# A change to a kernel

A Trainium2 kernel in Tile. Each change is traced through the code before it is run; then its result is given, and at the end why.

## The inputs

From the reference program:

~~~python
D_MODEL = 1024
BATCH = 1
SEQ = 512
DEPTH = 2
RET_WIDTH = D_MODEL // 2
RET_HEAD_DIM = 64
RET_HEADS = RET_WIDTH // RET_HEAD_DIM
DIFF_WIDTH = D_MODEL - RET_WIDTH
DIFF_HEAD_DIM = 64
DIFF_V_DIM = 2 * DIFF_HEAD_DIM
DIFF_HEADS = DIFF_WIDTH // DIFF_V_DIM
MIX_WIDTH = RET_WIDTH + DIFF_WIDTH
D_IN_PROJ = 4 * RET_WIDTH + 3 * DIFF_WIDTH
D_FF = -(-8 * D_MODEL // (3 * 256)) * 256
CHUNK = 128
Q_BLOCK = 128
EPS = 1e-6
CTX_LEN = 256
GRID_W = 64
N_MIXERS = 3
HEAD_DIM = 64
N_HEADS = D_MODEL // HEAD_DIM
N_KV_HEADS = max(1, N_HEADS // 4)
NA_WIN_H = 8
NA_WIN_W = 16
NA_QCOLS = 16
NA_KCOLS = NA_QCOLS + NA_WIN_W
SWA_RADIUS = 128
ROPE_THETA = 10000.0
D_FF_2 = ((8 * D_MODEL // 3 + 127) // 128) * 128
CONV_W = 3
RMS_EPS = 1e-6
NEG_INF = -1e30
N_LAYERS_NA = (DEPTH + N_MIXERS - 1) // N_MIXERS
N_LAYERS_SWA = (DEPTH + N_MIXERS - 2) // N_MIXERS
N_LAYERS_GA = (DEPTH + N_MIXERS - 3) // N_MIXERS
_drawn_inputs = setup_inputs
def setup_inputs(seed=0):
    out = dict(first_inputs(seed))
    for name, value in second_inputs(seed + 1).items():
        if name != "x":
            out[name + "_2"] = value
    return out
def setup_inputs(seed=0):
    import zlib
    import numpy as np
    out = dict(_drawn_inputs(seed))
    spreads = {}
    factors = {'ret_norm_g': 4.442,
     'dq_norm_g': 4.166,
     'dk_norm_g': 4.032,
     'lambda_q1': 2.861,
     'diff_norm_g': 3.921,
     'ffn_norm_g': 2.939,
     'ctx_2': 3.268,
     'b_mod_2': 3.475,
     'g_attn_2': 8.0,
     'g_ffn_2': 8.0,
     'na_g_q_2': 8.0,
     'na_g_k_2': 8.0,
     'na_rpb_2': 8.0,
     'swa_g_q_2': 8.0,
     'swa_g_k_2': 21.518,
     'swa_sink_2': 8.0,
     'ffn_conv_b_2': 8.0}
    for name, (base, spread) in spreads.items():
        noise = np.random.default_rng([zlib.crc32(name.encode()), seed]).standard_normal(out[name].shape)
        drawn = base * np.exp(spread * noise) if base else spread * noise
        out[name] = jnp.asarray(drawn.astype(out[name].dtype))
    for name, factor in factors.items():
        out[name] = (out[name] * factor).astype(out[name].dtype)
    return out
~~~

## The kernel

This version passes the check below. Parts that the changes do not touch are left out, as marked.

~~~python
import itertools
import math
from contextlib import ExitStack
import numpy as np
import concourse.bass as bass
import concourse.tile as tile
from concourse import mybir
from concourse.masks import make_identity
F32 = mybir.dt.float32
F32R = mybir.dt.float32r
AF = mybir.ActivationFunctionType
ALU = mybir.AluOpType
AX = mybir.AxisListType
PSUM = bass.MemoryType.PSUM
DRAM = bass.MemoryType.DRAM
P = 128
D = 1024
S = 512
NCTX = 256
NT = S // P
KD = D // P
DFF = 2816
NFF = DFF // P
NU = DFF // 256
EPS = 1e-6
BIG = 1e30
SW = 896
COLS = [("attn_norm_g", 16), ("ffn_norm_g", 16), ("g_attn", 16), ("g_ffn", 16), ("ret_g", 2), ("dq_g", 2),
        ("dk_g", 2), ("df_g", 2), ("na_gq", 1), ("na_gk", 1), ("c2", 16), ("conv_w", 2 * 3 * 44), ("conv_b", 2 * 44)]
ROWS = [("decay_f", 16), ("decay_b", 16), ("lam", 2 * 4 * 64), ("sink", 16), ("swa_gq", 64), ("swa_gk", 64)]
def offsets(parts):
    o, at = {}, 0
    for n, w in parts:
        o[n] = at
        at += w
    return o, at
CO, NCOL = offsets(COLS)
RO, NROW = offsets(ROWS)
TURNS = ("mm", "at", "mm", "at", "mm", "po")
NAS = (3, 3, 3, 3, 3, 3)
FS = (2, 1, 3, 2)
SWS = 0.75
A1P, BB, NMM, NAT, KB, NPT = 6, 6, 3, 2, 4, 3
GROUPS = [range(0, 2), range(2, 5), range(5, 8), range(8, 11)]
RAWB, WB, HB, DUPB, GRP = 3, 4, 7, 1, 3
PB, PTB, QQB, LA, NLA, LA1, LA2, NPB, QB = 8, 3, 8, 1, 1, 1, 2, 4, 4
class Act:
    def __init__(self):
        self.x, self.c = {}, {}
    def at(self, k, t0, n):
        t, o = (self.x, t0) if t0 < S else (self.c, t0 - S)
        h, l = t[k // 2]
        return h[:, k % 2, o:o + n], l[:, k % 2, o:o + n]
class Late:
    def __init__(self, n):
        self.n, self.q = n, []
    def __call__(self, f):
        self.q.append(f)
        if len(self.q) > self.n:
            self.q.pop(0)()
    def flush(self):
        while self.q:
            self.q.pop(0)()
class Fill:
    def __init__(self):
        self.q, self.credit, self.got = [], 0, {}
    def add(self, name, gen):
        self.q.append((name, gen))
    def one(self):
        w = next(self.q[0][1], None)
        if w is None:
            self.q.pop(0)
            return 0
        return w
    def step(self, n):
        self.credit += n
        while self.q and self.credit > 0:
            self.credit -= self.one()
    def need(self, name):
        while any(n == name for n, _ in self.q):
            self.one()
        return self.got.get(name)
class Kern:
    def __init__(self, tc, A, out, upto=None):
        self.tc, self.nc, self.A, self.out, self.upto = tc, tc.nc, A, out, upto
        self.n = 0
        self.back = iter(())
    def nm(self, s):
        self.n += 1
        return f"{s}_{self.n}"
    def t(self, pool, shape, tag, dt=F32, bufs=None):
        kw = {} if bufs is None else {"bufs": bufs}
        return pool.tile(shape, dt, tag=tag, name=self.nm(tag), **kw)
    def pool(self, es, name, bufs=2, side="left"):
        return es.enter_context(self.tc.tile_pool(name=self.nm(name), bufs=bufs, side=side, reuse_waits="tile"))
    def psum(self, es, name, bufs):
        return es.enter_context(self.tc.tile_pool(name=self.nm(name), bufs=bufs, space=PSUM, reuse_waits="tile"))
    def open_psum(self):
        self.pes = ExitStack()
        self.banks = {n: self.psum(self.pes, n, b) for n, b in (("mm", NMM), ("at", NAT), ("tp", 2), ("po", 1))}
        self.tpp = self.banks["tp"]
        self.turn = 0
    def bank(self, name):
        return self.t(self.banks[name], [P, 512], name)
    def alloc(self):
        self.turn += 1
        return self.bank(TURNS[self.turn % len(TURNS)])
    def col(self, name, i):
        o = CO[name] + i
        return self.cols[:, o:o + 1]
    def new_pairs(self, act, pairs, ctx):
        for p in pairs:
            act.x[p] = (self.t(self.H, [P, 2, S], "h", F32R), self.t(self.H, [P, 2, S], "l", F32R))
            if ctx:
                act.c[p] = (self.t(self.HC, [P, 2, NCTX], "hc", F32R), self.t(self.HC, [P, 2, NCTX], "lc", F32R))
    def load_w(self, parts, nk, n, pool=None, bufs=WB):
        nc = self.nc
        if isinstance(parts, tuple):
            return parts
        next(self.back, None)
        raw = self.t(self.wp, [P, 1024], "raw", bufs=RAWB)
        wh, wl = (self.t(pool or self.wp, [P, 1024], x, F32R, bufs=bufs) for x in ("wh", "wl"))
        rv = raw[:, :nk * n].rearrange("p (k n) -> p k n", k=nk)
        for p0, pn, c0, cn, src in parts:
            nc.sync.dma_start(rv[p0:p0 + pn, :, c0:c0 + cn], src)
        nc.scalar.copy(wh[:, :nk * n], raw[:, :nk * n])
# ... lines 127 to 129 left out
    def wparts(self, w, r0, nk, cols):
        parts, o = [], 0
        for c0, n in cols:
            parts.append((0, P, o, n, w[r0:r0 + nk * P, c0:c0 + n].rearrange("(k p) n -> p k n", p=P)))
            o += n
        return parts
    def wsrcs(self, w, cols, nk, ks=range(KD)):
        ks = list(ks)
        return [(ks[i:i + nk], self.wparts(w, ks[i] * P, nk, cols)) for i in range(0, len(ks), nk)]
    def early(self, srcs, n, pool=None, count=1):
        return [(ks, self.load_w(parts, len(ks), n, pool, count if pool else WB) if i < count else parts) for i, (ks, parts) in enumerate(srcs)]
    def mm3(self, ps, a, b, start, stop):
        mm = self.nc.tensor.matmul
        mm(ps, lhsT=a[0], rhs=b[0], start=start, stop=False)
        mm(ps, lhsT=a[0], rhs=b[1], start=False, stop=False)
        mm(ps, lhsT=a[1], rhs=b[0], start=False, stop=stop)
    def gemm_t(self, *a, **kw):
        for _ in self.gemm_t_steps(*a, **kw):
            pass
    def gemm_t_steps(self, act, srcs, n, groups, evac, alloc, pre=None):
        subs = [None] * len(srcs)
        nk = sum(len(ks) for ks, _ in srcs)
        for grp in groups:
            pss = [alloc() for _ in grp]
            cnt = 0
            for si, (ks, parts) in enumerate(srcs):
                if subs[si] is None:
                    subs[si] = self.load_w(parts, len(ks), n)
                    if pre and si == len(srcs) - 1:
                        pre()
                wh, wl = subs[si]
                for gi, i in enumerate(grp):
                    for kk, k in enumerate(ks):
                        self.mm3(pss[gi][:, :n], act.at(k, i * P, P), (wh[:, kk, :], wl[:, kk, :]), cnt + kk == 0, cnt + kk == nk - 1)
                    if si == len(srcs) - 1:
                        evac(i, pss[gi])
                    yield len(ks) * n / 1024
                cnt += len(ks)
    def gemm_f(self, *a, **kw):
        for _ in self.gemm_f_steps(*a, **kw):
            pass
    def gemm_f_steps(self, act, srcs, nf, ranges, evac, alloc, outer=False):
        subs = [None] * len(srcs)
        nk = sum(len(ks) for ks, _ in srcs)
        pss = {}
        for rs in ([[r] for r in ranges] if outer else [ranges]):
            for f in range(nf):
                for r in rs:
                    pss[f, r] = alloc()
            cnt = 0
            for si, (ks, parts) in enumerate(srcs):
                if subs[si] is None:
                    subs[si] = self.load_w(parts, len(ks), nf * P)
                wh, wl = subs[si]
                for f in range(nf):
                    for kk, k in enumerate(ks):
                        w = (wh[:, kk, f * P:(f + 1) * P], wl[:, kk, f * P:(f + 1) * P])
                        for r in rs:
                            self.mm3(pss[f, r][:, :r[1]], w, act.at(k, *r), cnt + kk == 0, cnt + kk == nk - 1)
                    if si == len(srcs) - 1 and rs[-1] == ranges[-1]:
                        evac(f, [(*r, pss[f, r]) for r in sorted(ranges)])
                    yield len(ks) * sum(r[1] for r in rs) / 1024
                cnt += len(ks)
    def pow_rstd(self, dst, v):
        self.nc.gpsimd.tensor_tensor(dst, v, self.mhalf[:, :v.shape[-1]], op=ALU.pow)
    def rstd(self, ss, width, pool):
        nc = self.nc
        v, r = self.t(pool, [P, 8], "rs_v", bufs=4), self.t(pool, [P, 8], "rs_r", bufs=4)
        n = ss.shape[-1]
        nc.vector.tensor_scalar(v[:, :n], ss, 1.0 / width, EPS, op0=ALU.mult, op1=ALU.add)
        self.pow_rstd(r[:, :n], v[:, :n])
        return r[:, :n]
    class Norm:
        def __init__(self, K, act, pool, tpp, nt, gain, shift=None):
            self.K, self.act, self.pool, self.tpp, self.nt, self.gain, self.shift = K, act, pool, tpp, nt, gain, shift
            self.ss = {}
            self.late = Late(NLA)
        def half(self, i, hf, xt):
            K, nc = self.K, self.K.nc
            if i not in self.ss:
                self.ss[i] = K.t(self.pool, [P, 2], "nss", bufs=6)
            jk = K.t(self.pool, [P, 512], "njk", bufs=1)
            nc.scalar.activation(jk, xt[:, 512 * hf:512 * hf + 512], AF.Square, accum_out=self.ss[i][:, hf:hf + 1])
            if hf == 1:
                self.tile(i, xt)
        def tile(self, i, xt):
# ... lines 216 to 224 left out
            self.nt -= 1
            if not self.nt:
                self.late.flush()
        def turn(self, i, xn):
# ... lines 229 to 231 left out
            for hb in range(2):
                ps = K.t(self.tpp, [P, 512], "tp")
                for k in range(4):
                    nc.tensor.transpose(ps[:, k * P:(k + 1) * P], xn[:, (4 * hb + k) * P:(4 * hb + k + 1) * P], K.ident)
                nv = K.t(pool, [P, 4, P], "nv", bufs=3)
                if s is not None and hb == 1:
                    for k in range(4):
                        nc.scalar.activation(nv[:, k, :], ps[:, k * P:(k + 1) * P], AF.Identity, bias=s[:, 4 + k:5 + k], scale=g[:, 4 + k:5 + k])
                else:
                    bc = lambda t: t[:, 4 * hb:4 * hb + 4].unsqueeze(2).to_broadcast([P, 4, P])
                    nc.vector.tensor_tensor(nv, ps.rearrange("p (k t) -> p k t", k=4), bc(g), op=ALU.mult)
                    if s is not None:
                        nc.vector.tensor_tensor(nv, nv, bc(s), op=ALU.add)
                for q in range(2):
# ... lines 246 to 249 left out
    def split(self, hl, v, engine):
        self.nc.scalar.copy(hl[0], v)
        engine.tensor_tensor(hl[1], v, hl[0].bitcast(F32), op=ALU.subtract)
    def split_gain(self, hl, ps, g):
        self.nc.scalar.mul(hl[0], ps, g)
        self.nc.vector.scalar_tensor_tensor(hl[1], ps, g, hl[0].bitcast(F32), op0=ALU.mult, op1=ALU.subtract)
    def head_rstd(self, q, nh, pool, dst):
        nc = self.nc
        sq = self.t(pool, [P, nh * 64], "junk", bufs=1)
        nc.scalar.activation(sq[:, :nh * 64], q, AF.Square)
        v = self.t(pool, [P, 8], "hss", bufs=4)
        nc.vector.tensor_reduce(v[:, :nh], sq[:, :nh * 64].rearrange("p (h d) -> p h d", d=64), axis=AX.X, op=ALU.add)
        nc.vector.tensor_scalar(v[:, :nh], v[:, :nh], 1.0 / 64, EPS, op0=ALU.mult, op1=ALU.add)
        self.pow_rstd(dst, v[:, :nh])
    def scale_heads(self, q, nh, r, engine):
        q3 = q.rearrange("p (h d) -> p h d", d=64)
        engine.tensor_tensor(q3, q3, r.unsqueeze(2).to_broadcast([P, nh, 64]), op=ALU.mult)
    def pair_scores(self, pss, q, k, qs, parts):
        mm = self.nc.tensor.matmul
        kh, kl = k
        for c0, cut in parts:
            for par, ps in enumerate(pss):
                e = slice(64 * par, 64 * par + 64)
                st, h, lo = q[par][:, qs], cut(kh[par]), cut(kl)[e]
                o = ps[:, c0:c0 + math.prod(h.shape[1:])]
                mm(o, lhsT=st, rhs=h, start=True, stop=False)
                mm(o, lhsT=st[e], rhs=lo, start=False, stop=True)
    def stack(self, q, c, ps, g):
        for par, t in enumerate(q):
            e, o = slice(64 * par, 64 * par + 64), slice(64 - 64 * par, 128 - 64 * par)
            ge = g if isinstance(g, float) else g[e]
            self.nc.scalar.mul(t[e, c], ps[e], ge)
            self.nc.vector.scalar_tensor_tensor(t[o, c], ps[e], ge, t[e, c].bitcast(F32), op0=ALU.mult, op1=ALU.subtract)
    def double(self, k, c, ps, g):
        kh, kl = k
        for par, t in enumerate(kh):
            e, o = slice(64 * par, 64 * par + 64), slice(64 - 64 * par, 128 - 64 * par)
            ge = g if isinstance(g, float) else g[e]
            self.nc.scalar.mul(t[e, c], ps[e], ge)
            self.nc.scalar.mul(t[o, c], ps[e], ge)
            self.nc.vector.scalar_tensor_tensor(kl[e, c], ps[e], ge, t[e, c].bitcast(F32), op0=ALU.mult, op1=ALU.subtract)
    def new_stack(self, pool, n, bufs):
        return [self.t(pool, [P, n], "qs", F32R, bufs=bufs) for _ in range(2)]
    def new_double(self, pool, n, bufs, lbufs):
        return [self.t(pool, [P, n], "kh", F32R, bufs=bufs) for _ in range(2)], self.t(pool, [P, n], "kl", F32R, bufs=lbufs)
    def turned(self, tpp, srcs):
        for i0 in range(0, len(srcs), 4):
            ps = self.t(tpp, [P, 512], "tp")
            m = min(4, len(srcs) - i0)
            self.transposes(ps, srcs[i0:i0 + m])
            yield slice(i0 * P, (i0 + m) * P), ps[:, :m * P]
    def transposes(self, ps, srcs):
        for i, s in enumerate(srcs):
            self.nc.tensor.transpose(ps[:, i * P:(i + 1) * P], s, self.ident)
    def setup(self, es):
        nc, tc, A = self.nc, self.tc, self.A
# ... lines 306 to 308 left out
        self.dp = es.enter_context(tc.tile_pool(name="dram", bufs=1, space=DRAM))
# ... lines 310 to 348 left out
        nc, A = self.nc, self.A
        ps = alloc()
# ... lines 351 to 369 left out
    def mod_gain(self, l, m, g, pool, n):
        gains, shifts = [], []
        for r in range(n):
            o = self.t(pool, [P, KD], "mg", bufs=4)
            self.nc.vector.scalar_tensor_tensor(o, self.modT[:, l, m + 1, :, r], 1.0, self.cols[:, CO[g] + 8 * l:CO[g] + 8 * l + 8],
                                                op0=ALU.add, op1=ALU.mult)
            gains.append(o)
            shifts.append(self.modT[:, l, m, :, r])
        return gains, shifts
    def gates(self, l, m, pool, n):
        out = []
        for r in range(n):
            t = self.t(pool, [P, D], "gt", bufs=n)
            self.nc.gpsimd.dma_start(t, self.modd[l, r, m * D:(m + 1) * D].partition_broadcast(P))
            out.append(t)
        return out
    def load_x(self, pool, src, nt, tag):
        x = []
        for i in range(nt):
            t = self.t(pool, [P, D], tag, bufs=nt)
            self.nc.sync.dma_start(t, src[i * P:(i + 1) * P, :])
            x.append(t)
        return x
    def adder(self, x, hook=None, gts=None, pool=None):
        nc = self.nc
        def add(i, hf, ps, last):
            xv = x[i][:, 512 * hf:512 * hf + 512]
            if gts is None:
                nc.vector.tensor_tensor(xv, ps, xv, op=ALU.add)
            else:
                t = self.t(pool, [P, 512], "ga", bufs=2)
                nc.vector.tensor_tensor(t, ps, gts[i // NT][:, 512 * hf:512 * hf + 512], op=ALU.mult)
                (nc.vector if last and hf else nc.gpsimd).tensor_tensor(xv, xv, t, op=ALU.add)
            if last and hook:
                hook(i, hf)
        return add
    def proj_out(self, w, mix, rows, pairs, add, order, grp, alloc, pre, then):
        for hf in range(2):
            srcs = [([2 * p, 2 * p + 1], rows(w, p, 512 * hf)) for p in pairs]
            groups = [order[i:i + grp] for i in range(0, len(order), grp)] if hf == 0 else [[i] for i in order]
            self.gemm_t(mix, srcs, 512, groups, lambda i, ps: add(i, hf, ps, True), alloc, then if hf else pre)
    def pair_rows(self, w, p, c0):
        return self.wparts(w, 2 * p * P, 2, [(c0, 512)])
    def grouped_rows(self, w, p, c0):
        pr, g = divmod(2 * p, 4)
        return [(64 * n, 64, 0, 512, w[(2 * pr + n) * 256 + g * 64:(2 * pr + n) * 256 + g * 64 + 128, c0:c0 + 512].rearrange("(k p) n -> p k n", p=64))
                for n in range(2)]
    def down(self, fa, wd, units, add, order, alloc, final, then=None):
        for hf in range(2):
            srcs = [([2 * u, 2 * u + 1], self.wparts(wd, 256 * u, 2, [(512 * hf, 512)])) for u in units]
            groups = [[i] for i in order] if final and hf else [order]
            self.gemm_t(fa, srcs, 512, groups, lambda i, ps: add(i, hf, ps, final), alloc, then if final and hf else None)
    def diff_cols(self, j):
        return [(2048 + 256 * j, 256), (2560 + 256 * j, 256)]
    def na_cols(self, pr):
        return [(P * pr, P), (1024 + P * pr, P), (2048 + P * pr, P)]
    def first_attn(self, l):
        if l < 2:
            return self.early(self.wsrcs(self.A["w_in"][l], self.diff_cols(0), 2), 512)
        if l == 2:
            return self.early(self.wsrcs(self.A["na_w_qkv"], self.na_cols(0), 2), 384)
        return self.early(self.wsrcs(self.A["swa_w_qkv"], [(1024, 512)], 2), 512)
    def attn1(self, l, act, first):
        nc, A = self.nc, self.A
# ... lines 434 to 436 left out
        tpp, alloc = self.tpp, self.alloc
# ... lines 438 to 441 left out
        ALL, TWO, ONE = [range(NT)], [[0, 1], [2, 3]], [[i] for i in range(NT)]
        fill = Fill()
        got = fill.got
        def tform(name, cols, post, groups=TWO, srcs=None):
            got[name] = tl = self.t(ap, [P, NT, 512], "tok", bufs=4)
            yield from self.gemm_t_steps(act, srcs or self.wsrcs(w, cols, 2), 512, groups, lambda i, ps: post(i, tl[:, i, :], ps), alloc)
        def plain(i, dst, ps):
            nc.scalar.copy(dst, ps)
        def silu(i, dst, ps):
            nc.scalar.activation(dst, ps, AF.Silu)
        def normed(i, dst, ps):
            nc.scalar.copy(dst, ps)
            rr = self.t(ap, [P, 8], "rr", bufs=2)
            self.head_rstd(dst, 8, ap, rr)
            self.scale_heads(dst, 8, rr, nc.vector)
        def diff_proj(j, groups=TWO, srcs=None):
            return tform(f"d{j}", self.diff_cols(j), normed, groups, srcs)
# ... lines 459 to 504 left out
        def diff_end(h, dah):
            ps = self.t(tpp, [P, 512], "tp")
            self.transposes(ps, [dah[:, i, :] for i in range(NT)])
            self.split_gain(mix.at(4 + h, 0, S), ps, self.sm[:, 2 + l:3 + l])
        def ret_proj(f):
            q, k = self.new_stack(ap, S, 4), self.new_double(ap, S, 4, 2)
            def ev(f, pl):
                if f == 0:
                    self.double(k, slice(0, S), pl[0][2], 1.0)
                else:
                    self.stack(q, slice(0, S), pl[0][2], 0.125)
            got[f"r{f}"] = q, k
            yield from self.gemm_f_steps(act, self.wsrcs(w, [(P * f, P), (512 + P * f, P)], 4), 2, [(0, 512)], ev, alloc)
# ... lines 518 to 541 left out
        def ret_values(f, i, st, ro, rv, rg):
            for par in range(2):
                nc.tensor.matmul(ro[64 * par:64 * par + 64, :], lhsT=rv[:, i, f * P + 64 * par:f * P + 64 * par + 64], rhs=st[par],
                                 start=i == 0, stop=i == NT - 1)
            if i == NT - 1:
                late(lambda: ret_end(f, ro, rg))
# ... lines 548 to 559 left out
        def ret_out(f, y):
            ps = self.t(tpp, [P, 512], "tp")
            self.transposes(ps, [y[:, i, :] for i in range(NT)])
            self.split_gain(mix.at(f, 0, S), ps, self.col("ret_g", l))
# ... lines 564 to 579 left out
    def ffn1(self, l, x, act, ap, add, first, mid, then):
        nc, A, tpp, alloc = self.nc, self.A, self.tpp, self.alloc
        wg, wu, wd = A["w_gate"][l], A["w_up"][l], A["w_down"][l]
        self.back = itertools.chain.from_iterable(self.mod_piece(l, m, ap, alloc, tpp) for m in range(6))
        for units in GROUPS:
# ... lines 585 to 590 left out
            for u in units:
                sg = {}
                def ev_g(f, pl):
                    sg[f] = self.t(ap, [P, 512], "sg", bufs=4)
                    for t0, n, ps in pl:
                        nc.scalar.activation(sg[f][:, t0:t0 + n], ps[:, :n], AF.Silu)
                def ev_u(f, pl):
                    nc.vector.tensor_tensor(sg[f], pl[0][2], sg[f], op=ALU.mult)
                    self.split(fa.at(2 * u + f, 0, S), sg[f], nc.gpsimd)
                self.gemm_f(act, self.wsrcs(wg, [(256 * u, 256)], 4) if u else first, 2, [(0, 512)] if u else [(0, 384), (384, 128)], ev_g, alloc, u == 0)
                self.new_pairs(fa, [u], False)
                self.gemm_f(act, self.wsrcs(wu, [(256 * u, 256)], 4), 2, [(0, 512)], ev_u, alloc)
            self.down(fa, wd, units, add, list(range(NT)), alloc, units[-1] == NU - 1, then)
    def run(self):
        nc, tc, A = self.nc, self.tc, self.A
        with ExitStack() as top:
            self.setup(top)
            self.open_psum()
            act = Act()
            tpp, alloc = self.tpp, self.alloc
            with ExitStack() as es:
                xp, npool, tpp = self.pool(es, "x0"), self.pool(es, "n"), self.tpp
                x = self.load_x(xp, A["x"], NT, "x")
                self.constants(npool)
                self.new_pairs(act, range(4), False)
                nm = self.Norm(self, act, npool, tpp, NT, [self.cols[:, CO["attn_norm_g"]:CO["attn_norm_g"] + 8]])
                for i in range(NT):
                    for hf in range(2):
                        nm.half(i, hf, x[i])
            first = None
            src = A["x"]
            hces = ExitStack()
            top.enter_context(hces)
            for l in range(2):
                xes = ExitStack()
                mix = self.attn1(l, act, first)
                xp, npool = self.pool(xes, "x"), self.pool(xes, "n")
                x, firsts = [], []
                act = Act()
                self.new_pairs(act, range(4), False)
                nm = self.Norm(self, act, npool, tpp, NT, [self.cols[:, CO["ffn_norm_g"] + 8 * l:CO["ffn_norm_g"] + 8 * l + 8]])
                self.proj_out(A["w_out"][l], mix, self.pair_rows, [2, 3, 0, 1], self.adder(x, lambda i, hf: nm.half(i, hf, x[i])),
                              list(range(NT)), NT, alloc, lambda: x.extend(self.load_x(xp, src, NT, "x")),
                              lambda: firsts.append(self.early(self.wsrcs(A["w_gate"][l], [(0, 256)], 4), 256, npool, 2)))
                with ExitStack() as fes:
                    ap = self.pool(fes, "f")
                    nxt = Act()
                    state = {}
                    def hook(i, hf):
                        if not state:
                            self.new_pairs(nxt, range(4), False)
                            if l == 0:
                                state["n"] = self.Norm(self, nxt, npool, tpp, NT, [self.cols[:, CO["attn_norm_g"] + 8:CO["attn_norm_g"] + 16]])
                            else:
                                state["n"] = self.Norm(self, nxt, npool, tpp, NT, *self.mod_gain(0, 0, "g_attn", npool, 1))
                        if hf == 1:
                            nc.sync.dma_start(self.xs[i * P:(i + 1) * P, :], x[i])
                        state["n"].half(i, hf, x[i])
                    if l == 1:
                        self.HC = self.pool(hces, "HC", HB, "right")
                    def context():
                        for p in range(4):
                            nxt.c[p] = (self.t(self.HC, [P, 2, NCTX], "hc", F32R), self.t(self.HC, [P, 2, NCTX], "lc", F32R))
                        cx = self.load_x(ap, A["ctx"], 2, "cx")
                        cn = self.Norm(self, nxt, npool, tpp, 2, *self.mod_gain(0, 0, "g_attn", npool, 2))
                        for i in range(2):
                            for hf in range(2):
                                cn.half(NT + i, hf, cx[i])
                    self.ffn1(l, x, act, ap, self.adder(x, hook), firsts.pop(), context if l == 1 else None,
                              lambda: firsts.append(self.first_attn(l + 1)))
                    first = firsts.pop()
                    act = nxt
                    src = self.xs
                    if l == 1 and self.upto == 1:
                        for i in range(NT):
                            nc.sync.dma_start(self.out[i * P:(i + 1) * P, :], x[i])
                xes.close()
            if self.upto == 1:
                self.pes.close()
                return
            self.block2(act, hces, first)
            self.pes.close()
    def normalise(self, ap, p, sm):
        nc = self.nc
        rec = self.t(ap, [P, 1], "rec", bufs=4)
        nc.vector.reciprocal(rec, sm)
        nc.vector.tensor_scalar(p, p, rec, None, op0=ALU.mult)
    def window(self, braw, off):
        return bass.AP(braw.tensor, braw.offset + off, [list(braw.ap[0]), [31, 8], [1, 32]])
    def na(self, act, first):
        nc, A = self.nc, self.A
        w = A["na_w_qkv"]
        aes = ExitStack()
        ap = self.pool(aes, "na", 2, "right")
        tpp, alloc = self.tpp, lambda: self.bank("mm")
        KCS, VAR = (0, 8, 24, 32), (0, 1, 1, 2)
        mix = Act()
        mask = self.t(ap, [P, 3, 32], "mask", bufs=1)
        nc.gpsimd.dma_start(mask, A["namask"])
        vd = self.t(self.dp, [8, S, P], "vd")
        groups = [(4,), (5,), (0,), (1,), (2,), (3,)]
        late = Late(LA2)
        fill = Fill()
        def unit(pr):
            qk = [self.t(ap, [P, 3, 384], "qk", bufs=3) for _ in range(2)]
            vb = self.t(ap, [P, 4, 2, P], "vb")
            fill.got[pr] = qk, vb
            def ev(i, ps):
                dst = qk[i // 3][:, i % 3, :]
                nc.scalar.copy(dst, ps[:, :384])
                if i < NT:
                    nc.sync.dma_start(vd[pr, i * P:(i + 1) * P, :], dst[:, 256:])
                rr = self.t(ap, [P, 4], "rr", bufs=2)
                self.head_rstd(dst[:, :256], 4, ap, rr)
                self.scale_heads(dst[:, :256], 4, rr, nc.vector)
            yield from self.gemm_t_steps(act, self.wsrcs(w, self.na_cols(pr), 2) if pr else first, 384, groups, ev, alloc)
            v4 = vd[pr].rearrange("(r c) f -> r c f", c=64)
            for c in range(4):
                for kt in range(2):
                    nc.sync.dma_start(vb[:, c, kt, :], v4[4 * kt:4 * kt + 4, KCS[c]:KCS[c] + 32, :])
        def prepare(pr, qk):
            q, k = self.new_stack(ap, 768, QB), self.new_double(ap, 768, KB, 1)
            ps = self.t(tpp, [P, 512], "tp")
            for i in range(NT):
                o = ps.rearrange("p (c r w) -> p r c w", c=4, w=16)[:, 2 * i:2 * i + 2]
                nc.tensor.transpose(o, qk[i // 3][:, i % 3, :P], self.ident)
            self.stack(q, slice(0, 512), ps, self.sm[:, 4:5])
            for c, ps in self.turned(tpp, [qk[i // 3][:, i % 3, P:256] for i in range(6)]):
                self.double(k, c, ps, self.col("na_gk", 0))
            for c, ps in self.turned(tpp, [qk[1][:, 1 + i, :P] for i in range(2)]):
                self.stack(q, slice(512, 768), ps, self.sm[:, 4:5])
            bias = []
            for par in range(2):
                braw = self.t(ap, [P, 265], "braw", bufs=1)
                nc.sync.dma_start(braw, A["rpb"][2 * pr + par])
                bb = []
                for v, off in enumerate((16, 8, 0)):
                    t = self.t(ap, [P, 8, 32], "bias", bufs=BB)
                    nc.gpsimd.tensor_tensor(t, mask[:, v, :].unsqueeze(1).to_broadcast([P, 8, 32]), self.window(braw, off), op=ALU.subtract)
                    bb.append(t)
                bias.append(bb)
            return q, k, bias
        def scores(c, q, k, bias):
            pss = [self.bank("at") for _ in range(2)]
            win = lambda t: t[:, :512].rearrange("p (r c) -> p r c", c=64)[:, :, KCS[c]:KCS[c] + 32]
            self.pair_scores(pss, q, k, slice(c * P, (c + 1) * P), [(256, lambda t: t[:, 512:]), (0, win)])
            return [softmax(ps, bias[par][VAR[c]]) for par, ps in enumerate(pss)]
        def softmax(ps, bias):
            mc, nm, sm = (self.t(ap, [P, 1], x, bufs=4) for x in ("mc", "nm", "sums"))
            nc.vector.tensor_reduce(mc, ps[:, 256:], axis=AX.X, op=ALU.min)
            nc.vector.tensor_tensor_reduce(out=ps[:, :256], in0=ps[:, :256], in1=bias.rearrange("p r w -> p (r w)"),
                                           scale=1.0, scalar=mc, op0=ALU.add, op1=ALU.min, accum_out=nm)
            p = self.t(ap, [P, 512], "p", bufs=NPB)
            nc.scalar.activation(p, ps, AF.Exp, scale=-1.0, bias=nm, accum_out=sm)
            self.normalise(ap, p, sm)
            return p
        def turned(srcs):
            (_, tp), = self.turned(tpp, srcs)
            pt = self.t(ap, [P, 512], "pt", bufs=NPT)
            nc.scalar.copy(pt, tp)
            return pt
        def values(pr, c, ps, po, qk, vb):
            pts = [turned([p[:, kt * P:(kt + 1) * P] for kt in range(4)]) for p in ps]
            pov = po.rearrange("p (r c w) -> p c r w", c=4, w=16)
            for kt in range(4):
                for par in range(2):
                    d = slice(64 * par, 64 * par + 64)
                    vs = vb[:, c, kt, d] if kt < 2 else qk[1][:, kt - 1, 256 + 64 * par:320 + 64 * par]
                    nc.tensor.matmul(pov[d, c], lhsT=vs, rhs=pts[par][:, kt * P:(kt + 1) * P], start=kt == 0, stop=kt == 3)
            if c == 3:
                split_out(pr, 0, S, po)
        def split_out(pr, t0, n, po):
            m = mix.at(pr, t0, n)
            nc.scalar.copy(m[0], po[:, :n])
            nc.vector.tensor_tensor(m[1], po[:, :n], m[0].bitcast(F32), op=ALU.subtract)
        def ctx_scores(q, k):
            pss = [self.bank("at") for _ in range(2)]
            for i in range(2):
                self.pair_scores(pss, q, k, slice(512 + i * P, 512 + (i + 1) * P), [(256 * i, lambda t: t[:, 512:])])
            return [ctx_softmax(ps) for ps in pss]
        def ctx_softmax(ps):
            nm, sm = (self.t(ap, [P, 2], x, bufs=2) for x in ("nm2", "sums2"))
            nc.vector.tensor_reduce(nm, ps.rearrange("p (i k) -> p i k", i=2), axis=AX.X, op=ALU.min)
            p = self.t(ap, [P, 512], "p", bufs=NPB)
            for i in range(2):
                nc.scalar.activation(p[:, 256 * i:256 * i + 256], ps[:, 256 * i:256 * i + 256], AF.Exp, scale=-1.0, bias=nm[:, i:i + 1], accum_out=sm[:, i:i + 1])
            rec = self.t(ap, [P, 2], "rec2")
            nc.vector.reciprocal(rec, sm)
            for i in range(2):
                nc.vector.tensor_scalar(p[:, 256 * i:256 * i + 256], p[:, 256 * i:256 * i + 256], rec[:, i:i + 1], None, op0=ALU.mult)
            return p
        def ctx_values(pr, ps, qk):
            pts = [turned([p[:, 256 * i + P * kt:256 * i + P * kt + P] for kt in range(2) for i in range(2)]) for p in ps]
            po = self.bank("po")
            for kt in range(2):
                for par in range(2):
                    nc.tensor.matmul(po[64 * par:64 * par + 64, :256], lhsT=qk[1][:, 1 + kt, 256 + 64 * par:320 + 64 * par],
                                     rhs=pts[par][:, 256 * kt:256 * kt + 256], start=kt == 0, stop=kt == 1)
            split_out(pr, S, NCTX, po)
        def pair(pr, qk, vb):
            q, k, bias = prepare(pr, qk)
# ... lines 792 to 796 left out
            late(lambda ps=ps: ctx_values(pr, ps, qk))
            po = []
            for c in range(4):
                ps = scores(c, q, k, bias)
                def then(c=c, ps=ps):
                    if not po:
                        po.append(self.bank("po"))
                    values(pr, c, ps, po[0], qk, vb)
                late(then)
                fill.step(NAS[2 + c])
        for pr in range(8):
            fill.add(pr, unit(pr))
        for pr in range(8):
            pair(pr, *fill.need(pr))
        late.flush()
        aes.close()
        return mix
    def conv(self, l, F, pl, pool, W):
        nc = self.nc
        t = self.t(pool, [P, W], "cu", bufs=4)
        cw = lambda tap: self.col("conv_w", (3 * l + tap) * 44 + F)
        stt = lambda o, a, tap: nc.vector.scalar_tensor_tensor(o, a, cw(tap), o, op0=ALU.mult, op1=ALU.add)
        for t0, n, ps in pl:
            nc.scalar.activation(t[:, t0:t0 + n], ps[:, :n], AF.Identity, bias=self.col("conv_b", 44 * l + F), scale=cw(1))
        for j, (t0, n, ps) in enumerate(pl):
            stt(t[:, t0 + 1:t0 + n], ps[:, :n - 1], 0)
            stt(t[:, t0:t0 + n - 1], ps[:, 1:n], 2)
            if j and t0 != S:
                m0, m, before = pl[j - 1]
                stt(t[:, t0:t0 + 1], before[:, m - 1:m], 0)
                stt(t[:, t0 - 1:t0], ps[:, 0:1], 2)
        return t
    def ffn2(self, l, x, act, nt, ap, alloc, add, order, first, mid, then):
        nc, A = self.nc, self.A
        wu, wd = A["ffn_w_up"][l], A["ffn_w_down"][l]
        W = nt * P
        whole = [(0, 512), (512, 256)][:1 + (nt > NT)]
        start = [(512, 256), (0, 512)] if nt > NT else [(0, 384), (384, 128)]
        for units in GROUPS:
            fa = Act()
            for u in units:
                av = {}
                def ev_a(f, pl):
                    av[f] = self.conv(l, 2 * u + f, pl, ap, W)
                def ev_g(f, pl):
                    g = self.conv(l, NFF + 2 * u + f, pl, ap, W)
                    nc.scalar.activation(g, g, AF.Silu)
                    nc.vector.tensor_tensor(g, av[f], g, op=ALU.mult)
                    for t0, n in whole:
                        self.split(fa.at(2 * u + f, t0, n), g[:, t0:t0 + n], nc.gpsimd)
                self.gemm_f(act, self.wsrcs(wu, [(256 * u, 256)], 4) if u else first, 2, whole if u else start, ev_a, alloc, u == 0)
                if u == 0:
                    mid()
                self.new_pairs(fa, [u], nt > NT)
                self.gemm_f(act, self.wsrcs(wu, [(DFF + 256 * u, 256)], 4), 2, whole, ev_g, alloc)
            self.down(fa, wd, units, add, order, alloc, units[-1] == NU - 1, then)
    def swa(self, act, qp, hces, first):
        nc, A = self.nc, self.A
        w = A["swa_w_qkv"]
        kv = self.t(qp, [P, 6, 512], "kv", bufs=1)
        rk = self.t(qp, [P, 6, 4], "rk", bufs=1)
        tab = self.t(qp, [P, 2, 2, NT, 64], "tab", bufs=1)
        rope = self.t(qp, [P, NT, 2, 32], "rt1", bufs=1)
        nc.gpsimd.dma_start(rope, A["rope"])
        cos, sin = rope[:, :, 0, :], rope[:, :, 1, :]
        for j, name in enumerate(("swa_gq", "swa_gk")):
            g1 = self.rows[:, RO[name]:RO[name] + 32].unsqueeze(1).to_broadcast([P, NT, 32])
            g2 = self.rows[:, RO[name] + 32:RO[name] + 64].unsqueeze(1).to_broadcast([P, NT, 32])
            nc.gpsimd.tensor_tensor(tab[:, j, 0, :, 0:32], cos, g1, op=ALU.mult)
            nc.gpsimd.tensor_tensor(tab[:, j, 0, :, 32:64], cos, g2, op=ALU.mult)
            nc.gpsimd.tensor_tensor(tab[:, j, 1, :, 0:32], sin, g2, op=ALU.mult)
            nc.vector.tensor_scalar(tab[:, j, 1, :, 0:32], tab[:, j, 1, :, 0:32], -1.0, None, op0=ALU.mult)
            nc.gpsimd.tensor_tensor(tab[:, j, 1, :, 32:64], sin, g1, op=ALU.mult)
        def rope_apply(v, nh, j, i):
            t1, t2 = (self.t(qp, [P, 8, 64], x, bufs=1)[:, :nh, :] for x in ("rt1", "rt2"))
            bc = lambda t: t.unsqueeze(1).to_broadcast([P, nh, t.shape[-1]])
            nc.vector.tensor_tensor(t1, v, bc(tab[:, j, 0, i, :]), op=ALU.mult)
            nc.gpsimd.tensor_tensor(t2[:, :, 0:32], v[:, :, 32:64], bc(tab[:, j, 1, i, 0:32]), op=ALU.mult)
            nc.gpsimd.tensor_tensor(t2[:, :, 32:64], v[:, :, 0:32], bc(tab[:, j, 1, i, 32:64]), op=ALU.mult)
            nc.vector.tensor_tensor(v, t1, t2, op=ALU.add)
        def ev_kv(i, ps):
            nc.scalar.copy(kv[:, i, :], ps)
            self.head_rstd(kv[:, i, :256], 4, qp, rk[:, i, :])
            k3 = kv[:, i, :256].rearrange("p (h d) -> p h d", d=64)
            if i < NT:
                rope_apply(k3, 4, 1, i)
            else:
                nc.vector.tensor_tensor(k3, k3, self.rows[:, RO["swa_gk"]:RO["swa_gk"] + 64].unsqueeze(1).to_broadcast([P, 4, 64]), op=ALU.mult)
            self.scale_heads(kv[:, i, :256], 4, rk[:, i, :], nc.vector)
        def q_unit(pr, gh):
            q = self.t(qp, [P, NT, 256], "q", bufs=2)
            fill.got[pr, gh] = q
            def ev(i, ps):
                v = q[:, i, :]
                for n in range(2):
                    nc.scalar.copy(v.rearrange("p (g n d) -> p n g d", g=2, n=2)[:, n], ps[:, P * n:P * n + P].rearrange("p (g d) -> p g d", g=2))
                rq = self.t(qp, [P, 4], "rq", bufs=2)
                self.head_rstd(v, 4, qp, rq)
                rope_apply(v.rearrange("p (h d) -> p h d", d=64), 4, 0, i)
                self.scale_heads(v, 4, rq, nc.vector)
            yield from self.gemm_t_steps(act, self.wsrcs(w, [(512 * pr + 256 * n + P * gh, P) for n in range(2)], 4), 256, [[i] for i in range(NT)], ev, lambda: alloc())
        self.gemm_t(act, first, 512, [[i] for i in (4, 5, 0, 1, 2, 3)], ev_kv, self.alloc)
        hces.close()
        mix = Act()
        aes = ExitStack()
        ap = self.pool(aes, "sw", 2, "right")
        mask = self.t(ap, [P, 768], "mask", bufs=1)
        nc.gpsimd.dma_start(mask, A["swmask"])
        def scores(pr, gh, j, k, q, runs, m0):
            ln = sum(P * len(r) for r in runs)
            sums, nm, es_, rec = (self.t(ap, [P, 4], x, bufs=4) for x in ("sums", "nm", "es", "rec"))
            ns = self.nsink[:, 8 * pr:8 * pr + 8].rearrange("p (n h g) -> p h g n", n=2, h=2)[:, gh]
            pb = []
            for g in range(2):
                pss = [self.t(scp, [P, 1024], "sc") for _ in range(2)]
                parts, o = [], 0
                for r in runs:
                    parts.append((o, lambda t, r=r: t[:, r[0] * P:r[-1] * P + P]))
                    o += P * len(r)
                self.pair_scores(pss, q[g], k, slice(j * P, (j + 1) * P), parts)
                for n, ps in enumerate(pss):
                    x = 2 * g + n
                    p = self.t(ap, [P, 640], "p", bufs=PB)
                    nc.vector.tensor_tensor_reduce(out=p[:, :ln], in0=ps[:, :ln], in1=mask[:, m0:m0 + ln], scale=1.0,
                                                   scalar=ns[:, g, n:n + 1], op0=ALU.add, op1=ALU.min, accum_out=nm[:, x:x + 1])
                    nc.scalar.activation(p[:, :ln], p[:, :ln], AF.Exp, scale=-1.0, bias=nm[:, x:x + 1], accum_out=sums[:, x:x + 1])
                    pb.append(p)
            nc.vector.tensor_tensor(es_.rearrange("p (g n) -> p g n", g=2), nm.rearrange("p (g n) -> p g n", g=2), ns, op=ALU.subtract)
            nc.scalar.activation(es_, es_, AF.Exp)
            nc.vector.tensor_tensor(es_, es_, sums, op=ALU.add)
            nc.vector.reciprocal(rec, es_)
            for x in range(4):
                nc.vector.tensor_scalar(pb[x][:, :ln], pb[x][:, :ln], rec[:, x:x + 1], None, op0=ALU.mult)
            return pb
        def values(pr, gh, j, pb, kts):
            po = self.t(tpp, [P, 512], "tp")
            for b, kt in enumerate(kts):
                tp = self.t(tpp, [P, 512], "tp")
                self.transposes(tp, [pb[2 * g + n][:, b * P:(b + 1) * P] for n in range(2) for g in range(2)])
                pt = self.t(ap, [P, 512], "pt", bufs=PTB)
                if b == 1:
                    nc.vector.tensor_copy(pt, tp)
                else:
                    nc.scalar.copy(pt, tp)
                for n in range(2):
                    c0 = 256 + 64 * (2 * pr + n)
                    nc.tensor.matmul(po[64 * n:64 * n + 64, :256], lhsT=kv[:, kt, c0:c0 + 64], rhs=pt[:, 256 * n:256 * n + 256],
                                     start=b == 0, stop=b == len(kts) - 1)
            h, lo = (t[:, :, j * P:(j + 1) * P] for t in mix.x[2 * pr + gh])
            po = po[:, :256].rearrange("p (g q) -> p g q", g=2)
            nc.scalar.copy(h, po)
            nc.vector.tensor_tensor(lo, po, h.bitcast(F32), op=ALU.subtract)
        late = Late(LA)
        turns = [(pr, gh) for pr in range(2) for gh in range(2)]
        fill = Fill()
        for t in turns:
            fill.add(t, q_unit(*t))
        alloc = self.alloc
        fill.need(turns[0])
        self.pes.close()
        es = ExitStack()
        scp, tpp = self.psum(es, "sc", 2), self.psum(es, "tp", 4)
        alloc = lambda: self.t(tpp, [P, 512], "tp")
        for pr, gh in turns:
            qt = fill.need((pr, gh))
            if gh == 0:
                k = self.new_double(ap, 768, 2, 1)
                for c, ps in self.turned(tpp, [kv[:, i, P * pr:P * pr + P] for i in range(6)]):
                    self.double(k, c, ps, 1.0)
            q = []
            for g in range(2):
                q.append(self.new_stack(ap, S, QQB))
                for c, ps in self.turned(tpp, [qt[:, i, P * g:P * g + P] for i in range(NT)]):
                    self.stack(q[g], c, ps, -0.125)
            self.new_pairs(mix, [2 * pr + gh], False)
            for j in range(NT):
                if j == NT - 1:
                    runs, m0 = [[j - 1, j], [4, 5]], 0
                else:
                    runs, m0 = [[4, 5], [j, j + 1]] + ([[j - 1]] if j else []), P
                pb = scores(pr, gh, j, k, q, runs, m0)
                late(lambda pr=pr, gh=gh, j=j, pb=pb, kts=[kt for r in runs for kt in r]: values(pr, gh, j, pb, kts))
                fill.step(SWS)
        late.flush()
        es.close()
        self.open_psum()
        aes.close()
        return mix
    def layer2(self, l, act, hces, first):
        nc, A = self.nc, self.A
        nt = 6 if l == 0 else NT
        order = [4, 5, 0, 1, 2, 3][6 - nt:]
        xes, qes = ExitStack(), ExitStack()
        if l == 0:
            mix = self.na(act, first)
            w, rows = A["na_w_o"], self.pair_rows
        else:
            mix = self.swa(act, self.pool(qes, "q", 2), hces, first)
            w, rows = A["swa_w_o"], self.grouped_rows
        qes.close()
        tpp, alloc = self.tpp, self.alloc
        xp, npool = self.pool(xes, "x"), self.pool(xes, "n")
        x, firsts = [], []
        act = Act()
        self.new_pairs(act, range(4), nt > NT)
        gains = self.mod_gain(l, 3, "g_ffn", npool, 1 + (nt > NT))
        nm = self.Norm(self, act, npool, tpp, nt, *gains)
        with ExitStack() as ges:
            gp = self.pool(ges, "g")
            gts = self.gates(l, 2, gp, 1 + (nt > NT))
            def load():
                x.extend(self.load_x(xp, self.xs, NT, "x"))
                if nt > NT:
                    x.extend(self.load_x(xp, A["ctx"], 2, "cx"))
            self.proj_out(w, mix, rows, range(4), self.adder(x, lambda i, hf: nm.half(i, hf, x[i]), gts, gp), order, 2 if l == 0 else 1, alloc, load,
                          lambda: firsts.append(self.early(self.wsrcs(A["ffn_w_up"][l], [(0, 256)], 4), 256, npool, 1 + l)))
        nxt = Act()
        state = {}
        def hook(i, hf):
            if l == 1:
                nc.sync.dma_start(self.out[i * P:(i + 1) * P, 512 * hf:512 * hf + 512], x[i][:, 512 * hf:512 * hf + 512])
                return
            if not state:
                self.new_pairs(nxt, range(4), True)
                state["n"] = self.Norm(self, nxt, npool, tpp, nt, *self.mod_gain(1, 0, "g_attn", npool, 2))
            if hf == 1 and i < NT:
                nc.sync.dma_start(self.xs[i * P:(i + 1) * P, :], x[i])
            state["n"].half(i, hf, x[i])
        with ExitStack() as fes:
            ap = self.pool(fes, "f")
            gts = []
            self.ffn2(l, x, act, nt, ap, alloc, self.adder(x, hook, gts, ap), order, firsts.pop(),
                      lambda: gts.extend(self.gates(l, 5, ap, 1 + (nt > NT))),
                      lambda: l or firsts.append(self.first_attn(3)))
        xes.close()
        return nxt, firsts.pop() if firsts else None
    def block2(self, act, hces, first):
        act, first = self.layer2(0, act, hces, first)
        self.layer2(1, act, hces, first)
def colvec(v):
    return np.ascontiguousarray(v.reshape(-1, 128).T)
# ... lines 1038 to 1093 left out
def build(nc, A, out, upto=None):
    with tile.TileContext(nc) as tc:
        Kern(tc, A, out, upto).run()
def kernel(**inputs):
    import concourse.bacc as _bacc
    from concourse.bass_utils import run_bass_kernel_spmd as _run
    nc = _bacc.Bacc("TRN2", target_bir_lowering=False, num_devices=1)
    arrays, args = {}, {}
    for n, a in host(inputs).items():
        arrays[f"in_{n}_dram"] = a
        args[n] = nc.dram_tensor(f"in_{n}_dram", a.shape, F32, kind="ExternalInput").ap()
    out = nc.dram_tensor("out_0_dram", (S, D), F32, kind="ExternalOutput").ap()
    build(nc, args, out)
    r = _run(nc, [arrays], core_ids=[0])
    return r.results[0]["out_0_dram"].reshape(1, S, D)
~~~

## The check

Each version is built for the chip and then run in the instruction-level simulator with its race detector on. The run must end, and the outputs must be finite and agree with the reference within bounds. A version can fail by a data race, a semaphore race, a deadlock, NaN or inf, wrong values, a read of memory that it has not written, or a refusal by the build. The simulator fills memory that was never written with NaN and refuses most reads of bytes that still belong to an earlier tile. Tile gives a tile its slot at its first write; tiles of one tag take their slots in the order in which the code first writes them, while other ready work may be reordered; a deadlock over slots is found when the kernel is built.

## Change 1, to the kernel above

~~~diff
--- before.py
+++ after.py
@@ -37,6 +37,7 @@
 CO, NCOL = offsets(COLS)
 RO, NROW = offsets(ROWS)
 TURNS = ("mm", "at", "mm", "at", "mm", "po")
+SWX = ("mm", "mm")
 NAS = (3, 3, 3, 3, 3, 3)
 FS = (2, 1, 3, 2)
 SWS = 0.75
@@ -851,7 +852,7 @@
                 self.gemm_f(act, self.wsrcs(wu, [(DFF + 256 * u, 256)], 4), 2, whole, ev_g, alloc)
             self.down(fa, wd, units, add, order, alloc, units[-1] == NU - 1, then)
     def swa(self, act, qp, hces, first):
-        nc, A = self.nc, self.A
+        nc, A, tpp = self.nc, self.A, self.tpp
         w = A["swa_w_qkv"]
         kv = self.t(qp, [P, 6, 512], "kv", bufs=1)
         rk = self.t(qp, [P, 6, 4], "rk", bufs=1)
@@ -894,7 +895,7 @@
                 self.head_rstd(v, 4, qp, rq)
                 rope_apply(v.rearrange("p (h d) -> p h d", d=64), 4, 0, i)
                 self.scale_heads(v, 4, rq, nc.vector)
-            yield from self.gemm_t_steps(act, self.wsrcs(w, [(512 * pr + 256 * n + P * gh, P) for n in range(2)], 4), 256, [[i] for i in range(NT)], ev, lambda: alloc())
+            yield from self.gemm_t_steps(act, self.wsrcs(w, [(512 * pr + 256 * n + P * gh, P) for n in range(2)], 4), 256, [[i] for i in range(NT)], ev, lambda: self.bank("mm"))
         self.gemm_t(act, first, 512, [[i] for i in (4, 5, 0, 1, 2, 3)], ev_kv, self.alloc)
         hces.close()
         mix = Act()
@@ -906,19 +907,25 @@
             ln = sum(P * len(r) for r in runs)
             sums, nm, es_, rec = (self.t(ap, [P, 4], x, bufs=4) for x in ("sums", "nm", "es", "rec"))
             ns = self.nsink[:, 8 * pr:8 * pr + 8].rearrange("p (n h g) -> p h g n", n=2, h=2)[:, gh]
+            more = [self.bank(x) for x in SWX] if ln > 512 else None
+            cut = lambda r: lambda t: t[:, r[0] * P:r[-1] * P + P]
             pb = []
             for g in range(2):
-                pss = [self.t(scp, [P, 1024], "sc") for _ in range(2)]
-                parts, o = [], 0
-                for r in runs:
-                    parts.append((o, lambda t, r=r: t[:, r[0] * P:r[-1] * P + P]))
-                    o += P * len(r)
-                self.pair_scores(pss, q[g], k, slice(j * P, (j + 1) * P), parts)
+                pss = [self.bank("at") for _ in range(2)]
+                self.pair_scores(pss, q[g], k, slice(j * P, (j + 1) * P), [(256 * i, cut(r)) for i, r in enumerate(runs[:2])])
+                if more:
+                    mss = [t[:, g * P:(g + 1) * P] for t in more]
+                    self.pair_scores(mss, q[g], k, slice(j * P, (j + 1) * P), [(0, cut(runs[2]))])
                 for n, ps in enumerate(pss):
                     x = 2 * g + n
                     p = self.t(ap, [P, 640], "p", bufs=PB)
-                    nc.vector.tensor_tensor_reduce(out=p[:, :ln], in0=ps[:, :ln], in1=mask[:, m0:m0 + ln], scale=1.0,
-                                                   scalar=ns[:, g, n:n + 1], op0=ALU.add, op1=ALU.min, accum_out=nm[:, x:x + 1])
+                    lead = ns[:, g, n:n + 1]
+                    if more:
+                        nc.vector.tensor_tensor_reduce(out=p[:, 512:], in0=mss[n], in1=mask[:, m0 + 512:m0 + 640], scale=1.0,
+                                                       scalar=lead, op0=ALU.add, op1=ALU.min, accum_out=nm[:, x:x + 1])
+                        lead = nm[:, x:x + 1]
+                    nc.vector.tensor_tensor_reduce(out=p[:, :512], in0=ps, in1=mask[:, m0:m0 + 512], scale=1.0,
+                                                   scalar=lead, op0=ALU.add, op1=ALU.min, accum_out=nm[:, x:x + 1])
                     nc.scalar.activation(p[:, :ln], p[:, :ln], AF.Exp, scale=-1.0, bias=nm[:, x:x + 1], accum_out=sums[:, x:x + 1])
                     pb.append(p)
             nc.vector.tensor_tensor(es_.rearrange("p (g n) -> p g n", g=2), nm.rearrange("p (g n) -> p g n", g=2), ns, op=ALU.subtract)
@@ -929,7 +936,7 @@
                 nc.vector.tensor_scalar(pb[x][:, :ln], pb[x][:, :ln], rec[:, x:x + 1], None, op0=ALU.mult)
             return pb
         def values(pr, gh, j, pb, kts):
-            po = self.t(tpp, [P, 512], "tp")
+            po = self.bank("po")
             for b, kt in enumerate(kts):
                 tp = self.t(tpp, [P, 512], "tp")
                 self.transposes(tp, [pb[2 * g + n][:, b * P:(b + 1) * P] for n in range(2) for g in range(2)])
@@ -951,12 +958,7 @@
         fill = Fill()
         for t in turns:
             fill.add(t, q_unit(*t))
-        alloc = self.alloc
         fill.need(turns[0])
-        self.pes.close()
-        es = ExitStack()
-        scp, tpp = self.psum(es, "sc", 2), self.psum(es, "tp", 4)
-        alloc = lambda: self.t(tpp, [P, 512], "tp")
         for pr, gh in turns:
             qt = fill.need((pr, gh))
             if gh == 0:
@@ -978,8 +980,6 @@
                 late(lambda pr=pr, gh=gh, j=j, pb=pb, kts=[kt for r in runs for kt in r]: values(pr, gh, j, pb, kts))
                 fill.step(SWS)
         late.flush()
-        es.close()
-        self.open_psum()
         aes.close()
         return mix
     def layer2(self, l, act, hces, first):
~~~

### Trace

**Step 1. Hunks in order.**
- H1: adds `SWX = ("mm", "mm")`, two PSUM tags.
- H2: `tpp = self.tpp` in `swa`: tag "tp" has 2 banks for the whole function; before it had 4.
- H3: `q_unit` projections take `self.bank("mm")` (3 banks).
- H4: `scores` replaces the [P,1024] "sc" tiles by two "at" banks per g, plus `more` (two "mm" banks) for the third run; the masked min-reduce is split in two and chained through `nm`.
- H5: `po` in `values` comes from "po" (1 bank).
- H6, H7: remove `self.pes.close()`, the pools `scp` and 4-bank `tp`, and `open_psum()`.

**Step 2. PSUM space and removed blocks.** The pools of `open_psum` stay open: 3+2+2+1 = 8 banks of [P,512] fp32, and no new pool opens. `run` still closes `self.pes` once. The name `alloc` is no longer used in `swa`; `ev_kv` uses `self.alloc`. The closed pools took their reuse waits with them; every new tile comes from a pool that stays open, and within a tag Tile orders a slot's new writer behind the old tile's readers.

**Step 3. Columns by j.**

| j | runs | ln | m0 | `more` |
|---|---|---|---|---|
| 0 | [4,5],[0,1] | 512 | 128 | None |
| 1 | [4,5],[1,2],[0] | 640 | 128 | two banks |
| 2 | [4,5],[2,3],[1] | 640 | 128 | two banks |
| 3 | [2,3],[4,5] | 512 | 0 | None |

The first two runs always hold 2 tiles, so `256 * i` equals the old offsets 0 and 256, and all 512 columns of each "at" bank are written. The third run goes to `mss[par][:, 0:128]`, columns g·128 to g·128+128 of `more[par]`. It is read with `mask[:, 640:768]` into `p[:, 512:640]`, the same mask and `p` columns as old offset 512, and 768 is the mask's width. `kts` still lists the tiles in column order: 4,5,1,2,0 for j=1. `cut(r)` binds `r` per call. For j=0 and 3 `p[:, 512:]` stays unwritten, and Exp, scaling and `values` (b = 0..3) stop at `ln` = 512.

**Step 4. Written-bits in shared banks.** Does a later `start=True` spoil an open group? The Trainium skill, "PSUM — Partial Sum Buffer", states that a first matmul clears the bits, not the data, over the bank, and that matmuls start and complete in program order. In `pair_scores`, `mm(o, ..., start=True, stop=False)` is followed at once by `mm(o, ..., start=False, stop=True)` on the same `o`. In an "at" bank the group at 0:256 is closed before the one at 256:512 starts. In `more[par]`, g=0 closes 0:128 before g=1 starts 128:256; the data of g=0 stays readable. No group is open when another clears its bank.

**Step 5. `more` written by TensorE at g=1 while VectorE reads g=0's columns.** This is one bank and two engines. Both accesses lie within one tile, where Tile serialises same-bank pairs of engines. The order needed is VectorE read of g=0, then the matmul of g=1, which is the code's order. The matmuls of g=1 into "at" wait for the same reads in any case, since "at" has 2 slots. No cycle arises from that edge.

**Step 6. Row tiles.** The second matmul of each pair uses 64 rows (`st[e]`, partitions 0:64 or 64:128), the first all 128. Two 64-row matmuls of different `par` go to different tiles: `pss[0]`/`pss[1]` and `more[0]`/`more[1]`. This is why `SWX` holds two banks: `more[0]` receives only rows 0:64 of the half-height kind, `more[1]` only 64:128, for both g.

**Step 7. The chained minimum.** First instruction: `scalar=lead` = `ns[:, g, n]`, `op1=min`, result in `nm[:, x]` = min(sink, min over the 128 columns). Second: `scalar=nm[:, x:x+1]`, `accum_out=nm[:, x:x+1]`, giving the minimum over sink and all 640 columns, the old value. That `scalar` seeds the reduction follows from the old line, where the sink enters `nm` the same way. Is `nm[:, x]` written before it is read? `lead = nm[...]` is set only inside `if more`, directly after the write. The Trainium skill, "VectorE: DVE Perf Modes", warns that a [P,1] statistic read as the next op's scalar is stale without a semaphore; Tile tracks this read-after-write on `nm` and emits the wait. Within the second instruction the scalar is an input of the main part and the accumulator is written out afterwards, so the seed is read before it is replaced. Each instruction has one PSUM tensor input, and all operands start at partition 0.

**Step 8. "mm" slots: `more` against the filler.** Can a suspended projection hold banks that `more` needs? `gemm_t_steps` has 2 sources (nk = 4 each) and single-tile groups. Each yield weighs 4·256/1024 = 1. After si=0 one bank is held open; after si=1 `evac` has been traced. So at most 1 bank is held at a yield, `more` takes 2, total 3 = `NMM`.

Credit with `SWS` = 0.75, turn 0, filling unit 1: j=0 credit 0.75→−0.25, one step (i0 si0, bank A open). j=1 `scores` takes B and C; then 0.5→−0.5 (i0 si1, A evacuated). j=2 `scores` needs two: A after `ev`'s copies, B and C after j=1's VectorE reads, all traced earlier. Then 0.25→−0.75 (i1 si0, open). j=3 has no `more`; credit 0, no step. `need` finishes unit 1. Later turns start at credit 0 with an exhausted generator already popped by `need`, and repeat this; in turn 3 the queue is empty.

Tile draws slots from the free pool and first-writes tiles of a tag in code order, so each "mm" tile waits only on readers traced before it.

**Step 9. "at", "tp", "po".** "at": g=1 waits on g=0's reduces, which need "p" slots. With `LA` = 1, `values(j−1)` is traced after `scores(j)`, so 4+4 = 8 = `PB` tiles are live; `scores(j+1)` follows `values(j−1)`. "tp": each `tp` is read by one copy directly after its transposes, and `turned` is consumed by `double`/`stack` before the next allocation; 2 slots suffice now that `po` has left the tag. "po": one tile per `values`, released by the two reads at its end, and the next `values` is traced later. Its groups `po[0:64]` and `po[64:128]` lie in different quadrants, so the two `start` flags are independent. The last earlier "po" user, the `kv` projection through `TURNS`, is evacuated in `ev_kv`.

**Step 10. Left-out lines.** Parts of `load_w` and `setup` (where `nsink` is presumably built) are not printed; the diff changes no call into them.

**Step 11. Weighing.** Columns, mask offsets and the minimum match the old version, PSUM stays at 8 banks, and no slot wait points forward in the trace. The riskiest new accesses are `nm[:, x]` as both seed and accumulator output, closed by the write just before `lead = nm[:, x:x + 1]`, and the "mm" tag filled to exactly 3, closed by the single-tile groups `[[i] for i in range(NT)]`. The version is expected to pass.

Verdict before the run: it passes the check (chance of passing: 80 in 100).

### Result

The version passed the check.

## Why change 1 passed

A near version failed with a data race:

~~~text
PsumBankConflict: PSUM bank conflict (core 0): PE WRITE(mm_4191_21198) and the earlier PE WRITE(mm_4191_21198) both use PSUM bank 2, partitions 0-31, and nothing orders them: the earlier instruction is PE instruction #12052 and engine PE is only synchronized with PE instructions through #12050. PSUM collision: two Tensor Engine matmuls from different row tiles (stationary operands at SBUF partitions 0 and 64, tiling mode 64x128) write the same PSUM bank quadrant (partitions 0-127 and 0-127) without ordering. The PE array runs different row tiles of one tiling mode concurrently; on trn2 this is NRT error 1004 (PSUM_COLLISION) at 4 or more fp32 columns per matmul and silently wrong sums at 1-2 [cut]
~~~

From that version to this one:

~~~diff
--- before.py
+++ after.py
@@ -38,5 +38,5 @@
 RO, NROW = offsets(ROWS)
 TURNS = ("mm", "at", "mm", "at", "mm", "po")
-SWX = "mm"
+SWX = ("mm", "mm")
 NAS = (3, 3, 3, 3, 3, 3)
 FS = (2, 1, 3, 2)
@@ -908,5 +908,5 @@
             sums, nm, es_, rec = (self.t(ap, [P, 4], x, bufs=4) for x in ("sums", "nm", "es", "rec"))
             ns = self.nsink[:, 8 * pr:8 * pr + 8].rearrange("p (n h g) -> p h g n", n=2, h=2)[:, gh]
-            more = self.bank(SWX) if ln > 512 else None
+            more = [self.bank(x) for x in SWX] if ln > 512 else None
             cut = lambda r: lambda t: t[:, r[0] * P:r[-1] * P + P]
             pb = []
@@ -914,6 +914,6 @@
                 pss = [self.bank("at") for _ in range(2)]
                 self.pair_scores(pss, q[g], k, slice(j * P, (j + 1) * P), [(256 * i, cut(r)) for i, r in enumerate(runs[:2])])
-                if more is not None:
-                    mss = [more[:, (2 * g + n) * P:(2 * g + n + 1) * P] for n in range(2)]
+                if more:
+                    mss = [t[:, g * P:(g + 1) * P] for t in more]
                     self.pair_scores(mss, q[g], k, slice(j * P, (j + 1) * P), [(0, cut(runs[2]))])
                 for n, ps in enumerate(pss):
@@ -921,5 +921,5 @@
                     p = self.t(ap, [P, 640], "p", bufs=PB)
                     lead = ns[:, g, n:n + 1]
-                    if more is not None:
+                    if more:
                         nc.vector.tensor_tensor_reduce(out=p[:, 512:], in0=mss[n], in1=mask[:, m0 + 512:m0 + 640], scale=1.0,
                                                        scalar=lead, op0=ALU.add, op1=ALU.min, accum_out=nm[:, x:x + 1])
~~~

The change holds because each 64-row tile of the PE array keeps its own PSUM bank. In `pair_scores`, `mm(o, lhsT=st[e], rhs=lo, start=False, stop=True)` takes its stationary operand at partition 0 for `par` 0 and at 64 for `par` 1. The rule comes from the Trainium skill, "PSUM — Partial Sum Buffer", and the message agrees: different row tiles of one tiling mode must not write the same quadrant of one bank at once, even on disjoint columns, and queue order does not separate them.

The near version used `more = self.bank(SWX)` and cut it as `more[:, (2 * g + n) * P:(2 * g + n + 1) * P]`, so both values of `par` wrote one tile. The message names `mm_4191_21198` on both sides, with stationary operands at partitions 0 and 64, which matches the `st[e]` matmuls, the only printed 64-row matmuls that write `more`, each 128 columns wide.

Here `SWX = ("mm", "mm")` and `mss = [t[:, g * P:(g + 1) * P] for t in more]` give each `par` its own tile, so a bank is shared only across g. The same matmul lines were safe before because `pss` held two "sc" tiles. The second bank fits: two for `more` and at most one held by a suspended `q_unit` make 3 = `NMM`. The chip: not run.

The trace in hindsight. Step 6 decided it: it tied the two banks of `SWX` to the row tiles at partitions 0 and 64. Step 11 did not rank that risk, although the near version broke there. The credits of step 8 (−0.25, −0.5, −0.75, 0), the 8 banks and the 8 "p" tiles recount.

Step 7 inferred the seeding role of `scalar` from the old line, step 5 relied on Tile serialising two engines on one bank, and step 10 guessed where `nsink` is built. The pass settles, in the simulator only, `nm[:, x]` as both seed and accumulator output, and, at the build, "mm" filled to 3 without a deadlock over slots.

To carry over. When a change packs several matmul outputs into one PSUM tile, check the start partition and height of each stationary operand: matmuls from different row tiles of one tiling mode that write the same quadrant, here 64 rows at partitions 0 and 64, need separate banks even on disjoint columns, or a wait or an explicit drain between them. Then count the extra banks against the tag's slots, including any held by a suspended generator.
